# A change to a kernel

A Trainium2 kernel in raw Bass. Each change is traced through the code before it is run; then its result is given, and at the end why.

## The inputs

From the reference program:

~~~python
D_MODEL = 1024
BATCH = 1
SEQ = 256
DEPTH = 2
N_A = DEPTH // 2
N_B = DEPTH - N_A
N_DENSE = (DEPTH + 1) // 2
N_MOE = DEPTH // 2
MEM_LEN = 256
HEAD_DIM = 64
MEM_HEADS = 4
MEM_DIM = MEM_HEADS * HEAD_DIM
MIX_DIM = D_MODEL - MEM_DIM
GLA_HEADS = 4
GLA_DV = MIX_DIM // GLA_HEADS
GLA_DK = GLA_DV // 2
GLA_KDIM = GLA_HEADS * GLA_DK
GLA_GATE_RANK = 16
GLA_GATE_NORM = 16.0
GLA_CHUNK = 64
DIFF_HEADS = MIX_DIM // (2 * HEAD_DIM)
DIFF_VDIM = 2 * HEAD_DIM
Q_BLOCK = 128
ROPE_THETA = 10000.0
FFN_DENSE = 2816
N_EXPERTS = 8
TOP_K = 2
FFN_EXPERT = 3584
MOE_BLOCK = 256
EPS = 1e-6
A_SPLITS = (GLA_KDIM, 2 * GLA_KDIM, 2 * GLA_KDIM + MIX_DIM, 2 * GLA_KDIM + 2 * MIX_DIM,
            2 * GLA_KDIM + 2 * MIX_DIM + GLA_GATE_RANK)
W_IN_A = 2 * GLA_KDIM + 2 * MIX_DIM + GLA_GATE_RANK + MEM_DIM
W_IN_B = MIX_DIM + MEM_DIM
kernel_name = "yoco_gla_diffattn_moe_memory"
_drawn_inputs = setup_inputs
def setup_inputs(seed: int = 0) -> dict:
    key = jax.random.key(seed)
    ks = list(jax.random.split(key, 32))
    it = iter(ks)
    def normal(shape, scale):
        return jax.random.normal(next(it), shape, jnp.float32) * scale
    def w(shape, fan_in):
        return normal(shape, fan_in ** -0.5)
    def gain(shape):
        return 1.0 + normal(shape, 0.02)
    return {
        "x": normal((BATCH, SEQ, D_MODEL), 1.0),
        "mem": normal((BATCH, MEM_LEN, D_MODEL), 1.0),
        "g_mix": gain((DEPTH, D_MODEL)),
        "g_ffn": gain((DEPTH, D_MODEL)),
        "w_mem_kv": w((DEPTH, D_MODEL, 2 * MEM_DIM), D_MODEL),
        "w_out": w((DEPTH, D_MODEL, D_MODEL), D_MODEL),
        "w_in_a": w((N_A, D_MODEL, W_IN_A), D_MODEL),
        "w_gk_up": w((N_A, GLA_GATE_RANK, GLA_KDIM), GLA_GATE_RANK),
        "b_gk": normal((N_A, GLA_KDIM), 0.01),
        "g_gla": gain((N_A, GLA_DV)),
        "g_kv": gain((D_MODEL,)),
        "w_kv": w((D_MODEL, 2 * MIX_DIM), D_MODEL),
        "w_in_b": w((N_B, D_MODEL, W_IN_B), D_MODEL),
        "lambda_q1": normal((N_B, HEAD_DIM), 0.1),
        "lambda_k1": normal((N_B, HEAD_DIM), 0.1),
        "lambda_q2": normal((N_B, HEAD_DIM), 0.1),
        "lambda_k2": normal((N_B, HEAD_DIM), 0.1),
        "g_subln": gain((N_B, DIFF_VDIM)),
        "w_dense_gate": w((N_DENSE, D_MODEL, FFN_DENSE), D_MODEL),
        "w_dense_up": w((N_DENSE, D_MODEL, FFN_DENSE), D_MODEL),
        "w_dense_down": w((N_DENSE, FFN_DENSE, D_MODEL), FFN_DENSE),
        "w_router": w((N_MOE, D_MODEL, N_EXPERTS), D_MODEL),
        "w_exp_gate": w((N_MOE, N_EXPERTS, D_MODEL, FFN_EXPERT), D_MODEL),
        "w_exp_up": w((N_MOE, N_EXPERTS, D_MODEL, FFN_EXPERT), D_MODEL),
        "w_exp_down": w((N_MOE, N_EXPERTS, FFN_EXPERT, D_MODEL), FFN_EXPERT),
        "g_final": gain((D_MODEL,)),
    }
def setup_inputs(seed=0):
    import zlib
    import numpy as np
    out = dict(_drawn_inputs(seed))
    spreads = {}
    factors = {'b_gk': 8.0, 'g_kv': 3.203, 'g_subln': 2.723, 'g_final': 2.809}
    for name, (base, spread) in spreads.items():
        noise = np.random.default_rng([zlib.crc32(name.encode()), seed]).standard_normal(out[name].shape)
        drawn = base * np.exp(spread * noise) if base else spread * noise
        out[name] = __import__('jax').numpy.asarray(drawn.astype(out[name].dtype))
    for name, factor in factors.items():
        out[name] = (out[name] * factor).astype(out[name].dtype)
    return out
~~~

## The kernel

This version passes the check below. Parts that the changes do not touch are left out, as marked.

~~~python
import math
from contextlib import ExitStack
import concourse.bass as bass
from concourse import mybir
F32 = mybir.dt.float32
F32R = mybir.dt.float32r
U32 = mybir.dt.uint32
I32 = mybir.dt.int32
ALU = mybir.AluOpType
ACT = mybir.ActivationFunctionType
AX = mybir.AxisListType
P = 128
D = 1024
S = 256
KT = D // P
TT = S // P
# ... lines 17 to 22 left out
F_DENSE, F_EXP, NE = 2816, 3584, 8
# ... lines 24 to 30 left out
C_ID, C_IOTA, C_STRICT, C_CAUSAL, C_GLA, C_ROPE, C_EPS = 0, 128, 384, 512, 640, 704, 832
C_N = 833
def prefill_slots(w):
    slots, first = [], {}
    def add(stage, src, k0, kt, n0, n):
# ... lines 36 to 50 left out
    def blocks(stage, src, nb):
        for b in range(nb):
            add(stage, src, 0, 4, 512 * b, 512)
            add(stage, src, 4, 4, 512 * b, 512)
    blocks("out_a", w["w_out"][0], 2)
    n = F_DENSE // 256
    for i in range(n + 1):
        if i < n:
            add("dense", w["w_dense_gate"][0], 0, 8, 256 * i, 256)
            add("dense", w["w_dense_up"][0], 0, 8, 256 * i, 256)
        if i > 0:
            add("dense", w["w_dense_down"][0], 2 * (i - 1), 2, 0, D)
    blocks("in_b", w["w_in_b"][0], 2)
    blocks("kv", w["w_kv"], 3)
    for pair in (3, 0, 1, 2):
        add("out_b", w["w_out"][1], 2 * pair, 2, 0, D)
# ... lines 67 to 71 left out
def trunk(nc, x, mem, g_mix, g_ffn, w_mem_kv, w_out, w_in_a, w_gk_up, b_gk, g_gla, g_kv, w_kv, w_in_b,
# ... lines 73 to 77 left out
    NPRE = first["experts"]
    routed_rows = nc.dram_tensor("routed_rows", ((NE + 1) * P, D), F32).ap()
    normed_rows = nc.dram_tensor("normed_rows", (S, D), F32).ap()
    with ExitStack() as ctx:
        def sb(name, shape, dt=F32):
            return ctx.enter_context(nc.sbuf_tensor(name, shape, dt))
        def sem(name):
            return ctx.enter_context(nc.semaphore(name))
        raw = sb("raw", [P, RAW, SLOT])
        ones = sb("ones", [P, P])
        small = sb("small", [P, 136])
        rsc = sb("rsc", [P, 8, TT, NE])
        idx8 = sb("idx8", [P, TT, 8], U32)
        route_gate = sb("route_gate", [P, TT, NE + 1])
        route_rank = sb("route_rank", [P, TT, NE])
# ... lines 93 to 99 left out
        cst = sb("cst", [P, C_N])
        SCATTER_BANKS = (3, 7, 0, 7)
        LAST_BANKS = (3, 7, 0, 1)
        ps = ctx.enter_context(nc.psum_tensor("ps", [P, 8, 512], F32))
# ... lines 104 to 122 left out
        oh = sb("oh", [P, TT, P])
# ... lines 124 to 129 left out
        ident = cst[:, C_ID:C_ID + P]
        cos_sin = cst[:, C_ROPE:C_ROPE + 128].rearrange("p (t c d) -> p t c d", t=TT, c=2)
        eps = cst[:, C_EPS:C_EPS + 1]
        ss, rms, rs = small[:, 0:2], small[:, 2:4], small[:, 4:6]
        nmax, rsum = small[:, 8:14], small[:, 20:26]
        rinv = small[:, 128:136]
        lamc = small[:, 32:40]
        hss, hrms, hrs = small[:, 40:52], small[:, 52:64], small[:, 64:76]
        blend = small[:, 120:123]
        primed = small[0:1, 26:27]
        cur_rank, cur_gate = small[:, 76:78], small[:, 78:80]
        rt = small[:, 80:120]
        gq, gk_, gb, gd = (T[0:GDK, i, :] for i in range(4))
        ge, gf, qi, ki = (T[0:GDK, i, :] for i in range(4, 8))
        state = [T[0:GDK, i, 0:3 * GDV].rearrange("p (n v) -> p n v", n=3) for i in (2, 5)]
        kdT = [T[:, i, 576:768].rearrange("p (t n) -> p t n", t=TT) for i in (2, 5)]
        sT = [T[:, i, 768:1024].rearrange("p (t n) -> p t n", t=TT) for i in (2, 5)]
# ... lines 147 to 160 left out
        top8, fidx, msk, sel1, sel2, row_of, row1, row2 = (rsc[:, i, :, :] for i in range(8))
        gate1, gate2 = top8, fidx
# ... lines 163 to 165 left out
        oh_rs = e_h[:, 0:S].rearrange("p (t n) -> p t n", t=TT)
# ... lines 167 to 176 left out
        slot_used = sem("slot_used")
# ... lines 178 to 226 left out
        router_in = sem("router_in")
        route_turned = sem("route_turned")
        route_act = sem("route_act")
# ... lines 230 to 235 stand in the diff
        top_d = sem("top_d")
        top_e = sem("top_e")
        chosen = sem("chosen")
        ranks = sem("ranks")
# ... lines 240 to 247 left out
        oh_ready = sem("oh_ready")
# ... lines 249 to 263 left out
        dve_step = sem("dve_step")
# ... lines 265 to 324 left out
        def _(sp):
# ... lines 326 to 328 left out
            for s, (src, k0, kt, n0, n) in enumerate(slots):
                if s == 2:
                    sp.dma_start(H[:, 1, :], mem[0, P:2 * P, :]).then_inc(mem_in[1], 16)
                if s == 4:
                    with nc.allow_non_contiguous_dma(reason="the other blocks of the constants"):
                        sp.dma_start(cst[:, C_IOTA:C_N], consts[:, C_IOTA:C_N]).then_inc(const_in, 16)
# ... lines 335 to 341 left out
            def expert_loads(sweep):
                base = NPRE + sweep * NE * PER_EXPERT
                with sp.Fori(0, NE) as e:
                    u = 0
                    for j in range(STEPS + 1):
# ... lines 347 to 355 left out
                        if sweep == 0 and j == 3:
# ... lines 357 to 385 left out
        def _(pool):
# ... lines 387 to 389 left out
            pool.dma_start(gain[:, :], gains[0].to_broadcast([P, D])).then_inc(gain_in, 16)
# ... lines 391 to 393 left out
            pool.dma_start(ggla[:, :], g_gla[0:1, :].to_broadcast([P, GDV])).then_inc(small_in, 16)
            pool.dma_start(gsub[:, :], g_subln[0:1, :].to_broadcast([P, DV])).then_inc(small_in, 16)
            for i, v in enumerate((lambda_q1, lambda_k1, lambda_q2, lambda_k2)):
                pool.dma_start(lam4[:, i, :], v[0:1, :].to_broadcast([P, HEAD_DIM])).then_inc(small_in, 16)
            with nc.allow_non_contiguous_dma(reason="router columns"):
                pool.dma_start(w_r, w_router[0].rearrange("(k p) n -> p k n", p=P)).then_inc(router_in, 16)
            for n, used in zip(range(1, len(gains)), (2, 6, 8, 10, 14)):
# ... lines 401 to 406 left out
                pool.dma_start(gain[:, :], gains[n].to_broadcast([P, D])).then_inc(gain_in, 16)
# ... lines 408 to 414 left out
                    nc.gpsimd.memset(qmT[HEAD_DIM:P, :, :], 0.0).then_inc(q_zero, 1)
            pool_steps = [0]
            def link(ins):
                pool_steps[0] += 1
# ... lines 419 to 424 stand in the diff
            link(nc.gpsimd.tensor_tensor(row_of, row_of, route_rank[:, :, :], ALU.add))
            link(nc.gpsimd.tensor_tensor(row_of, row_of, row1, ALU.add))
            nc.gpsimd.tensor_tensor(row1, row_of, sel1, ALU.mult)
            link(nc.gpsimd.tensor_tensor(row2, row_of, sel2, ALU.mult))
            rows = rsc[:, 6:8, :, :].rearrange("p c t e -> p (c t) e")
# ... lines 430 to 436 stand in the diff
            for t in range(TT):
                pool.dma_start(normed_rows[P * t:P * t + P, :], H[:, t, :]).then_inc(copy_sent, 16)
            pool.wait_ge(zeros_out, 16 * (NE + 1))
            pool.wait_ge(rows_ready, 1)
            for t in range(TT):
                for c in range(2):
                    pool.indirect_dma_start(routed_rows[0:NE * P, :],
                                            bass.IndirectOffsetOnAxis(ap=idx8[:, t, c:c + 1], axis=0), H[:, t, :], None,
# ... lines 445 to 448 left out
        def _(act):
            steps = [0]
            def link(ins):
                steps[0] += 1
                ins.then_inc(act_step, 1)
                act.wait_ge(act_step, steps[0])
            split = [0]
            def split_to(end):
                for s in range(split[0], end):
                    kt, n = slot_shape(s)
                    act.wait_ge(raw_in[s % RAW], 16 * (s // RAW + 1))
                    if s >= SPLIT:
                        act.wait_ge(slot_used, s - SPLIT + 1)
# ... lines 462 to 465 left out
            def turn(tiles=range(TT)):
                n = turns[0]
                for t in tiles:
                    for half in range(2):
                        act.wait_ge(turned, 4 * n + 2 * t + half + 1)
                        nc.scalar.activation(
                            act_hi[:, 4 * half:4 * half + 4, P * t:P * t + P],
                            ps[:, turn_bank(n, t, half), :].rearrange("p (k n) -> p k n", k=4), ACT.Copy).then_inc(turn_hi, 1)
                    turns[0] += t == TT - 1
            def prime(func):
                nc.scalar.activation(primed, ones[0:1, 0:1], func)
            def norm(ready, counts, tile0=None, table=True):
                if table:
                    prime(ACT.Sqrt)
                for t in range(TT):
                    act.wait_ge(ready, counts[t])
                    link(nc.scalar.activation(H[:, t, :], xres[:, t, :], ACT.Square, accum_out=ss[:, t:t + 1]))
                    nc.scalar.activation(rms[:, t:t + 1], ss[:, t:t + 1], ACT.Sqrt, bias=eps, scale=1.0 / D)\
                      .then_inc(rms_ready, 1)
                    if t == 0 and tile0 is not None:
                        tile0()
            def proj(after, dst, src, func=ACT.Copy, ahead=3, scale=1.0):
                split_to(after + ahead)
                act.wait_ge(slot_used, after)
                nc.scalar.activation(dst, src, func, scale=scale).then_inc(proj_out, 1)
            def unit_exp(u):
                nk = unit_keys(u)
                act.wait_ge(u_max, u + 1)
                for i in range(2):
                    c = 2 * (u % 3) + i
                    ins = nc.scalar.activation(sc[:, u % 3, 256 * i:256 * i + nk], unit_scores_bank(u)[:, i, :],
                                               ACT.Exp, bias=nmax[:, c:c + 1], accum_out=rsum[:, c:c + 1])
# ... lines 498 to 520 left out
            act.wait_ge(slot_used, 4)
# ... lines 522 to 536 left out
            nc.scalar.activation(gf, gf, ACT.Exp, scale=-1.0).then_inc(gk_act, 1)
# ... lines 538 to 558 left out
            nc.scalar.activation(ge, gd, ACT.Exp, scale=1.0 / 16).then_inc(gk_act, 1)
            nc.scalar.activation(gf, gd, ACT.Exp, scale=-1.0 / 16).then_inc(gk_act, 1)
# ... lines 561 to 567 left out
            nc.scalar.activation(ge, gb, ACT.Exp, scale=1.0 / 16).then_inc(gk_act, 1)
            act.wait_ge(gk_vec, 5)
            nc.scalar.activation(gf, gd, ACT.Exp, scale=1.0 / 16).then_inc(gk_act, 1)
# ... lines 571 to 604 left out
            for i in range(n_ff + 1):
# ... lines 606 to 608 left out
                if i > 0:
# ... lines 610 to 613 left out
                    if i > 2:
                        act.wait_ge(slot_used, base - 3)
# ... lines 616 to 619 left out
                if i < n_ff:
                    act.wait_ge(slot_used, base + 1)
                    nc.scalar.activation(f_gate, ps[:, i % 2, :], ACT.Silu).then_inc(ff_silu, 1)
# ... lines 623 to 625 left out
            def evacuate(n, t, last_slot, *moves, scale=1.0):
                if t == 0:
                    act.wait_ge(block0_done, n)
                else:
                    act.wait_ge(slot_used, last_slot + 1)
# ... lines 631 to 680 left out
            prime(ACT.Exp)
            act.wait_ge(lam_v, 1)
            nc.scalar.activation(lamc[:, 2:4], lamc[:, 0:2], ACT.Exp).then_inc(lam_a, 1)
# ... lines 684 to 730 left out
            prime(ACT.Sqrt)
# ... lines 732 to 741 left out
            split_to(NPRE)
# ... lines 743 to 752 left out
                  .then_inc(route_act, 1)
            route_rms(0, 6)
            route_copy(0, 0)
# ... lines 756 to 767 stand in the diff
                      .then_inc(xg_h, 1)
            def evacuate_y(i, sweep=0):
                act.wait_ge(slot_used, (i + sweep * NE) * PER_EXPERT + NPRE)
                nc.scalar.activation(y_hi[:, 0:512], ps[:, 5, :], ACT.Copy).then_inc(e_yo, 1)
                nc.scalar.activation(y_hi[:, 512:1024], ps[:, 6, :], ACT.Copy).then_inc(e_yo, 1)
            def experts(sweep):
                done = sweep * NE
                base = NPRE + done * PER_EXPERT
                def split_slots(e, u0, n):
                    for s in range(base + u0, base + u0 + n):
                        act.wait_ge(raw_in[s % RAW], e * (16 * PER_EXPERT // RAW) + 16 * (s // RAW + 1))
                        act.wait_ge(slot_used, e * PER_EXPERT + s - E_SPLIT + 1)
                        nc.scalar.activation(e_whi[:, (s - NPRE) % E_SPLIT, :], raw[:, s % RAW, :], ACT.Copy)\
# ... lines 781 to 785 left out
                def expert(e, last):
                    for j in range(STEPS):
                        split_slots(e, gate_end(j), 2)
                        if j == 0:
                            evacuate_y(e, sweep)
# ... lines 791 to 796 left out
                        act.wait_ge(slot_used, e * PER_EXPERT + base + gate_end(j))
                        nc.scalar.activation(e_h[:, :], ps[:, j % 2, :], ACT.Silu).then_inc(e_silu, 1)
# ... lines 799 to 801 left out
                    hidden(e, STEPS - 1)
                    if not last:
                        split_slots(e, PER_EXPERT + 1, 1)
                        gathered(sweep, e + 1)
# ... lines 806 to 813 stand in the diff
            act.wait_ge(slot_used, NPRE)
            experts(0)
            act.wait_ge(routed, 1)
            over = act.value_load(flag[0:1, 0:1], min_val=0, max_val=S)
            with act.If(over > P):
                evacuate_y(NE)
                experts(1)
                act.wait_ge(slot_used, 2 * NE * PER_EXPERT + NPRE)
            prime(ACT.Sqrt)
            for n in range(2):
                if n == 0:
                    act.wait_ge(last_down, 1)
                else:
                    act.wait_ge(slot_used, NE * PER_EXPERT + NPRE)
# ... lines 828 to 831 left out
        def _(dve):
            steps = [0]
            def link(ins):
                steps[0] += 1
                ins.then_inc(dve_step, 1)
                dve.wait_ge(dve_step, steps[0])
            split = [0]
            def split_to(end):
                for s in range(split[0], end):
                    kt, n = slot_shape(s)
                    dve.wait_ge(hi_ready, s + 1)
                    nc.vector.tensor_tensor(w_lo[:, s % SPLIT, 0:kt * n], raw[:, s % RAW, 0:kt * n],
                                            w_hi[:, s % SPLIT, 0:kt * n].bitcast(F32), ALU.subtract)\
# ... lines 845 to 847 left out
            def turn(tiles=range(TT)):
                n = turns[0]
                for t in tiles:
                    for half in range(2):
                        dve.wait_ge(turn_hi, 4 * n + 2 * t + half + 1)
                        ks = slice(4 * half, 4 * half + 4)
                        nc.vector.tensor_tensor(
                            act_lo[:, ks, P * t:P * t + P], ps[:, turn_bank(n, t, half), :].rearrange("p (k n) -> p k n", k=4),
                            act_hi[:, ks, P * t:P * t + P].bitcast(F32), ALU.subtract).then_inc(turn_lo, 1)
                    turns[0] += t == TT - 1
            norms = [0]
            def norm(signal, streams, new=True, sums=None, tile0=None):
                n = norms[0]
                for t in range(TT):
                    if sums is not None:
                        sums(t)
                    if t == 1 and tile0 is not None:
# ... lines 865 to 867 left out
                    if new:
                        dve.wait_ge(rms_ready, TT * (streams - 1) + t + 1)
                        link(nc.vector.reciprocal(rs[:, t:t + 1], rms[:, t:t + 1]))
                    nc.vector.scalar_tensor_tensor(out=H[:, t, :], in0=xres[:, t, :], scalar=rs[:, t:t + 1],
                                                   in1=gain[:, :], op0=ALU.mult, op1=ALU.mult).then_inc(signal, 1)
                norms[0] += 1
            def residual(t, half, bank):
                xs = xres[:, t, 512 * half:512 * half + 512]
                nc.vector.tensor_tensor(xs, xs, ps[:, bank, :], ALU.add).then_inc(add_done, 1)
            def unit_max(u):
# ... lines 878 to 880 left out
                nc.vector.tensor_reduce(nmax[:, c:c + 2], scores, AX.X, ALU.max, negate=True).then_inc(u_max, 1)
            def unit_prob(u):
# ... lines 883 to 887 left out
                if units[u][0] == "mem":
                    nc.vector.reciprocal(rinv[:, r:r + 2], rsum[:, c:c + 2]).then_inc(u_prob, 1)
                    return
                link(nc.vector.reciprocal(rinv[:, r:r + 2], rsum[:, c:c + 2]))
                link(nc.vector.tensor_scalar(w, rinv[:, r + 1:r + 2], rsum[:, c:c + 1], lamc[:, 5:6],
                                             ALU.mult, ALU.mult))
                nc.vector.scalar_tensor_tensor(out=b0, in0=b1, scalar=w, in1=b0, op0=ALU.mult, op1=ALU.add)\
# ... lines 895 to 910 left out
            nc.vector.memset(ones[:, :], 1.0).then_inc(ones_in, 1)
# ... lines 912 to 925 left out
            nc.vector.tensor_reduce(lamc[:, 0:2], lam4[:, 0:3:2, :], AX.X, ALU.add).then_inc(lam_v, 1)
            dve.wait_ge(gk_act, 4)
            link(nc.vector.scalar_tensor_tensor(out=ge, in0=ge, scalar=0.0, in1=gf, op0=ALU.min, op1=ALU.subtract))
            nc.vector.tensor_tensor_scan(gb, ki, ge, 0.0, ALU.mult, ALU.add).then_inc(gk_vec, 1)
# ... lines 930 to 935 left out
            nc.vector.tensor_tensor(chunks(gd), chunks(gb), at(CHUNK // 2 - 1), ALU.subtract).then_inc(gk_vec, 1)
# ... lines 937 to 958 left out
            nc.vector.tensor_tensor(ki, gk_, gf, ALU.mult).then_inc(gk_vec, 1)
            nc.vector.tensor_tensor(chunks(gd), at(CHUNK - 1), chunks(gb), ALU.subtract).then_inc(gk_vec, 1)
# ... lines 961 to 964 left out
            nc.vector.tensor_tensor(gk_, gk_, gf, ALU.mult).then_inc(gk_vec, 1)
# ... lines 966 to 1029 left out
            dve.wait_ge(slot_used, first["dense"] - 2)
            residual(1, 0, 7)
            split_to(first["dense"] + 1)
            def out_a_sums(t):
                if t == 0:
                    dve.wait_ge(tile0_done, 1)
                else:
                    dve.wait_ge(slot_used, first["dense"])
# ... lines 1038 to 1046 left out
            for i in range(n_ff + 1):
# ... lines 1048 to 1050 left out
                if i > 0:
                    dve.wait_ge(ff_hi, i)
                    nc.vector.tensor_tensor(f_lo[:, (i - 1) % 2, :, :], (ps[:, 0, :] if i == 1 else f_h)
                                            .rearrange("p (m s) -> p m s", m=2),
                                            f_hi[:, (i - 1) % 2, :, :].bitcast(F32), ALU.subtract).then_inc(ff_lo, 1)
                    split_to(base + (3 if i < n_ff - 1 else 4 if i < n_ff else 2))
                if i < n_ff:
                    dve.wait_ge(ff_silu, i + 1)
                    dve.wait_ge(slot_used, base + 2)
                    if i > 0:
                        dve.wait_ge(ff_lo, i)
                    nc.vector.tensor_tensor(f_h, f_gate, ps[:, 2 + i % 2, :], ALU.mult).then_inc(ff_h, 1)
            b, k, o = first["in_b"], first["kv"], first["out_b"]
            def dense_sums(t):
                if t == 0:
                    dve.wait_ge(tile0_done, 2)
                else:
                    dve.wait_ge(slot_used, b)
# ... lines 1069 to 1123 left out
            link(nc.vector.tensor_tensor(lamc[:, 4:5], lamc[:, 3:4], lamc[:, 2:3], ALU.subtract))
            link(nc.vector.tensor_scalar(lamc[:, 5:6], lamc[:, 4:5], -LAMBDA_INIT, None, ALU.add))
            link(nc.vector.tensor_scalar(gsub[:, :], gsub[:, :], 1.0 - LAMBDA_INIT, None, ALU.mult))
# ... lines 1127 to 1134 left out
            for i in range(D0 + 3, U + 1):
# ... lines 1136 to 1139 left out
                if i == D0 + 4:
                    dve.wait_ge(mem_hi, 1)
                    nc.vector.tensor_tensor(act_lo[:, 6:8, :], ps[:, 7, :].rearrange("p (k n) -> p k n", k=2),
                                            act_hi[:, 6:8, :].bitcast(F32), ALU.subtract).then_inc(mem_lo, 1)
                if i == D0 + 6:
                    split_to(o + 3)
            def head_norm(part):
                dve.wait_ge(diff_rms, part + 1)
                hs = HALVES[part]
                link(nc.vector.reciprocal(hrs.rearrange("p (t h) -> p t h", t=TT)[:, :, hs],
                                          hrms.rearrange("p (t h) -> p t h", t=TT)[:, :, hs]))
                for t in range(TT):
                    for h in range(3 * part, 3 * part + 3):
                        ins = nc.vector.scalar_tensor_tensor(out=H[:, t, DV * h:DV * h + DV],
                                                             in0=diff_o[:, t, DV * h:DV * h + DV],
                                                             scalar=hrs[:, DH * t + h:DH * t + h + 1],
                                                             in1=gsub[:, :], op0=ALU.mult, op1=ALU.mult)
                ins.then_inc(heads_out, 1)
            def heads_low(part):
                two, one = heads_bank(part)
                dve.wait_ge(heads_hi, part + 1)
                nc.vector.tensor_tensor(act_lo[:, 3 * part:3 * part + 2, :], two.rearrange("p (h n) -> p h n", h=2),
                                        act_hi[:, 3 * part:3 * part + 2, :].bitcast(F32), ALU.subtract)
                nc.vector.tensor_tensor(act_lo[:, 3 * part + 2, :], one, act_hi[:, 3 * part + 2, :].bitcast(F32),
                                        ALU.subtract).then_inc(heads_lo, 1)
# ... lines 1165 to 1171 left out
            split_to(NPRE)
            def out_b_sums(t, then=None):
                if t == 0:
                    dve.wait_ge(tile0_done, 3)
                else:
                    dve.wait_ge(slot_used, o + 4)
                for half in range(2):
                    residual(t, half, ACC_BANK[t, half])
                    if then is not None:
                        then(t, half)
            def gained(t, half):
                hs = slice(512 * half, 512 * half + 512)
                dve.wait_ge(add_done, 8 + 2 * t + half + 1)
                nc.vector.tensor_tensor(H[:, t, hs], xres[:, t, hs], gain[:, hs], ALU.mult).then_inc(h_ready, 1)
            def rms_inverse(t):
                dve.wait_ge(rms_ready, TT * 3 + t + 1)
                link(nc.vector.reciprocal(rs[:, t:t + 1], rms[:, t:t + 1]))
            lg = rt[:, 8:24].rearrange("p (t e) -> p t e", t=TT)
            def choose(t):
                dve.wait_ge(logits_out, t + 1)
# ... lines 1192 to 1197 stand in the diff
            out_b_sums(0)
            dve.wait_ge(gain_in, 16 * (norms[0] + 1))
            norms[0] += 1
# ... lines 1201 to 1204 left out
            dve.wait_ge(route_turned, 3)
            nc.vector.tensor_copy(route_x[:, 0:4, P:2 * P], ps[:, 2, :].rearrange("p (k n) -> p k n", k=4))\
              .then_inc(route_vec, 1)
# ... lines 1208 to 1222 stand in the diff
                                                op1=ALU.mult))
            link(nc.vector.tensor_scalar(route_rank[:, :, :], route_rank[:, :, :], -1.0, None, ALU.add))
            for t in range(TT):
# ... lines 1226 to 1241 stand in the diff
                    nc.vector.tensor_scalar(oh[:, t, :], cst[:, C_IOTA + P * sweep:C_IOTA + P * sweep + P],
                                            cur_rank[:, t:t + 1], None, ALU.is_equal).then_inc(oh_ready, 1)
            def gathered(sweep, e, halves=range(2)):
                for half in halves:
                    dve.wait_ge(xg_h, sweep * 2 * NE + 2 * e + half + 1)
                    nc.vector.tensor_tensor(xg_lo[:, 4 * half:4 * half + 4, :],
                                            ps[:, 1 + 2 * half, :].rearrange("p (k n) -> p k n", k=4),
                                            xg_hi[:, 4 * half:4 * half + 4, :].bitcast(F32), ALU.subtract)\
                      .then_inc(xg_l, 1)
            def experts(sweep):
                done = sweep * NE
                cd = sweep * (2 * NE + 1)
                def first_one_hot():
                    nc.vector.tensor_copy(cur_rank.rearrange("p (t o) -> p t o", o=1), route_rank[:, :, 0:1])\
                      .then_inc(cur_done, 1)
                    dve.wait_ge(cur_done, cd + 1)
                    one_hot(sweep)
                base = NPRE + done * PER_EXPERT
                def add_tile(i, t):
                    for n in (2 * t, 2 * t + 1):
                        dve.wait_ge(e_comb, (i + sweep * (NE + 1)) * 4 + n + 1)
                        xs = xres[:, t, 512 * (n % 2):512 * (n % 2) + 512]
                        nc.vector.scalar_tensor_tensor(out=xs, in0=ps[:, SCATTER_BANKS[n], :],
                                                       scalar=cur_gate[:, t:t + 1], in1=xs,
                                                       op0=ALU.mult, op1=ALU.add).then_inc(e_add, 1)
                def split_slots(e, u0, n):
                    for s in range(base + u0, base + u0 + n):
                        dve.wait_ge(hi_ready, e * PER_EXPERT + s + 1)
                        r = (s - NPRE) % E_SPLIT
                        nc.vector.tensor_tensor(e_wlo[:, r, :], raw[:, s % RAW, :],
                                                e_whi[:, r, :].bitcast(F32), ALU.subtract).then_inc(lo_ready, 1)
                def remainder_y(i):
                    for n in range(2):
                        ns = slice(512 * n, 512 * n + 512)
                        dve.wait_ge(e_yo, 2 * (i + sweep * (NE + 1)) + n + 1)
                        nc.vector.tensor_tensor(y_lo[:, ns], ps[:, 5 + n, :], y_hi[:, ns].bitcast(F32), ALU.subtract)\
                          .then_inc(e_ylo, 1)
                def hidden(e, j):
                    dve.wait_ge(e_hi, (e + done) * STEPS + j + 1)
                    nc.vector.tensor_tensor(h_lo[j % 2], ps[:, 4, :].rearrange("p (m n) -> p m n", m=4),
                                            h_hi[j % 2].bitcast(F32), ALU.subtract).then_inc(e_lo, 1)
                def column(table, e):
                    return table[:, :, e:e + 1] if isinstance(e, int) else table[:, :, bass.ds(e, 1)]
                def expert(e, last):
                    for j in range(STEPS):
# ... lines 1287 to 1292 stand in the diff
                            nc.vector.tensor_copy(cur_rank.rearrange("p (t o) -> p t o", o=1),
                                                  column(route_rank, e + 1)).then_inc(cur_done, 1)
                            dve.wait_ge(cur_done, 2 * e + cd + 3)
                            one_hot(sweep)
# ... lines 1297 to 1303 left out
                        dve.wait_ge(slot_used, e * PER_EXPERT + base + gate_end(j) + 2)
                        nc.vector.tensor_tensor(e_h[:, :], e_h[:, :], ps[:, 2 + j % 2, :], ALU.mult).then_inc(e_hr, 1)
                        if j == 0:
                            dve.wait_ge(cur_done, 2 * e + cd + 2)
# ... lines 1308 to 1311 left out
                    if not last:
                        split_slots(e, PER_EXPERT + 1, 1)
                        gathered(sweep, e + 1)
                if sweep == 0:
                    split_slots(0, 0, 1)
# ... lines 1317 to 1324 stand in the diff
                    gathered(sweep, 0)
                with dve.Fori(0, NE - 1) as e:
                    expert(e, False)
                expert(NE - 1, True)
                return cd, remainder_y, add_tile
            cd, remainder_y, add_tile = experts(0)
# ... lines 1331 to 1333 left out
            with dve.If(over > P):
                remainder_y(NE)
                nc.vector.tensor_copy(last_gates, route_gate[:, :, NE:NE + 1]).then_inc(cur_done, 1)
                dve.wait_ge(cur_done, cd + 2 * NE + 1)
# ... lines 1338 to 1341 left out
            nc.vector.tensor_copy(last_gates, route_gate[:, :, NE:NE + 1]).then_inc(last_gate, 1)
            for n in range(2):
                ns = slice(512 * n, 512 * n + 512)
                dve.wait_ge(last_yo, n + 1)
                nc.vector.tensor_tensor(y_lo[:, ns], ps[:, 5 + n, :], y_hi[:, ns].bitcast(F32), ALU.subtract)\
                  .then_inc(last_ylo, 1)
            dve.wait_ge(last_gate, 1)
            for n in range(2):
                for t in range(TT):
                    dve.wait_ge(last_comb, 2 * n + t + 1)
                    xs = xres[:, t, 512 * n:512 * n + 512]
                    nc.vector.scalar_tensor_tensor(out=xs, in0=ps[:, LAST_BANKS[2 * t + n], :], scalar=cur_gate[:, t:t + 1],
                                                   in1=xs, op0=ALU.mult, op1=ALU.add).then_inc(last_add, 1)
            dve.wait_ge(gain_in, 16 * (norms[0] + 1))
            for t in range(TT):
                dve.wait_ge(rms_ready, TT * 4 + t + 1)
                link(nc.vector.reciprocal(rs[:, t:t + 1], rms[:, t:t + 1]))
                for hs in ((slice(0, D),) if t == 0 else (slice(0, 512), slice(512, D))):
                    nc.vector.scalar_tensor_tensor(out=H[:, t, hs], in0=xres[:, t, hs], scalar=rs[:, t:t + 1],
                                                   in1=gain[:, hs], op0=ALU.mult, op1=ALU.mult).then_inc(out_ready, 1)
        @block.tensor
        def _(pe):
# ... lines 1364 to 1399 left out
            def mark(ins):
                ins.then_inc(slot_used, 1)
            def halves(b):
# ... lines 1403 to 1483 left out
            def half_block(held, bank, t, i, turn_no, first_tile=block0_done):
# ... lines 1485 to 1493 left out
                if t == TT - 1:
                    ins.then_inc(slot_used, 1)
                elif i == 1:
                    ins.then_inc(first_tile, 1)
            def narrow_block(held, reg, t):
# ... lines 1499 to 1504 left out
                if t == TT - 1:
                    ins.then_inc(slot_used, 1)
# ... lines 1507 to 1755 left out
            def memory_out(t, w):
                for kk in range(2):
                    ins = out_product(6 + kk, t, w, kk)
                if t == TT - 1:
                    ins.then_inc(slot_used, 1)
# ... lines 1761 to 1828 left out
            route_logits(1, 0)
            pe.wait_ge(route_act, 3)
            route_logits(1, 1)
# ... lines 1832 to 1846 stand in the diff
            def experts(sweep):
                done = sweep * NE
                base = NPRE + done * PER_EXPERT
                n_oh = sweep * 2 * NE
                if sweep:
                    pe.wait_ge(oh_ready, n_oh + 2)
                    pe.wait_ge(e_add, 4 * (NE + 1))
# ... lines 1854 to 1861 stand in the diff
                            pe.wait_ge(e_ylo, 2 * (i + sweep * (NE + 1)) + n + 1)
                        elif n == 1:
                            pe.wait_ge(e_add, 4 * (i + sweep * (NE + 1)) + 2)
                        dst, sel, ns = ps[:, SCATTER_BANKS[2 * t + n], :], ohT[:, P * t:P * t + P], slice(512 * n, 512 * n + 512)
# ... lines 1866 to 1870 left out
                def product(e, u0, bank, first=False):
                    for half in range(2):
# ... lines 1873 to 1879 left out
                        ins.then_inc(slot_used, 1)
# ... lines 1881 to 1892 left out
                def down(e, j, u0, parts=range(2)):
                    pe.wait_ge(e_lo, (e + done) * STEPS + j + 1)
                    for half in parts:
# ... lines 1896 to 1902 left out
                        ins.then_inc(slot_used, 1)
                def last_slot(e, j, u):
# ... lines 1905 to 1913 left out
                    ins.then_inc(slot_used, 1)
                def expert(e, last):
                    for j in range(STEPS):
                        if j == 2:
                            pe.wait_ge(e_add, (e + sweep * (NE + 1)) * 4 + 4)
# ... lines 1919 to 1923 left out
                        if j == 2:
                            pe.wait_ge(oh_ready, 2 * e + n_oh + 2)
                            for t in range(TT):
                                ins = nc.tensor.transpose(ps[:, 7, P * t:P * t + P], oh[:, t, :], ident)
                            ins.then_inc(oh_turned, 1)
                        product(e, gate_end(j), ps[:, 2 + j % 2, :])
                        if j == 0:
                            if sweep == 0:
# ... lines 1932 to 1937 left out
                    if not last and sweep == 0:
                        turn_rows(e)
                    elif not last:
                        pe.wait_ge(oh_ready, 2 * e + n_oh + 4)
                        gather(oh)
# ... lines 1943 to 1973 left out
    half = HEAD_DIM // 2
# ... lines 1975 to 2000 left out
~~~

## The check

Each version is built for the chip and then run in the instruction-level simulator with its race detector on. The run must end, and the outputs must be finite and agree with the reference within bounds. A version can fail by a data race, a semaphore race, a deadlock, NaN or inf, wrong values, a read of memory that it has not written, or a refusal by the build. The simulator fills memory that was never written with NaN and refuses most reads of bytes that still belong to an earlier tile.

## Change 1, to the kernel above

~~~diff
--- before.py
+++ after.py
@@ -230,6 +230,8 @@
         route_vec = sem("route_vec")
         totals = sem("totals")
         ranked = sem("ranked")
+        gate_inverse = sem("gate_inverse")
+        gated = sem("gated")
         oh_rs_ready = sem("oh_rs_ready")
         h_scaled = sem("h_scaled")
         pool_step = sem("pool_step")
@@ -419,6 +421,9 @@
                 ins.then_inc(pool_step, 1)
                 pool.wait_ge(pool_step, pool_steps[0])
             pool.wait_ge(ranked, 1)
+            for t in range(TT):
+                nc.gpsimd.tensor_scalar(oh[:, t, :], cst[:, C_IOTA:C_IOTA + P], route_rank[:, t, 0:1], None, ALU.is_equal)\
+                  .then_inc(oh_ready, 1)
             iota8 = cst[:, C_IOTA:C_IOTA + NE].rearrange("p (o e) -> p o e", o=1).to_broadcast([P, TT, NE])
             nc.gpsimd.tensor_scalar(row1, route_rank[:, :, :], P - 0.5, 1.0e6, ALU.is_gt, ALU.mult)
             link(nc.gpsimd.tensor_scalar(row_of, iota8, float(P), None, ALU.mult))
@@ -430,7 +435,15 @@
             for n in (4, 2, 1):
                 link(nc.gpsimd.tensor_tensor(rows[:, :, 0:n], rows[:, :, 0:n], rows[:, :, n:2 * n], ALU.add))
             nc.gpsimd.tensor_copy(idx8[:, :, 0:2], rsc[:, 6:8, :, 0].rearrange("p c t -> p t c")).then_inc(rows_ready, 1)
+            def per_token(column):
+                return column.rearrange("p (t o) -> p t o", o=1).to_broadcast([P, TT, NE])
+            pool.wait_ge(gate_inverse, 1)
+            nc.gpsimd.tensor_tensor(gate1, sel1, per_token(rt[:, 4:6]), ALU.mult)
+            link(nc.gpsimd.tensor_tensor(rt[:, 6:8], rt[:, 2:4], rt[:, 4:6], ALU.mult))
+            link(nc.gpsimd.tensor_tensor(gate2, sel2, per_token(rt[:, 6:8]), ALU.mult))
+            nc.gpsimd.tensor_tensor(route_gate[:, :, 1:NE + 1], gate1, gate2, ALU.add).then_inc(gated, 1)
             pool.wait_ge(disp, 2)
+            pool.wait_ge(slot_used, NPRE + 8)
             for t in range(TT):
                 nc.gpsimd.tensor_scalar(H[:, t, :], H[:, t, :], rs[:, t:t + 1], None, ALU.mult).then_inc(h_scaled, 1)
             pool.wait_ge(h_scaled, TT)
@@ -756,12 +769,13 @@
             route_copy(0, 1)
             route_rms(1, 4)
             route_copy(1, 1)
-            prime(ACT.Exp)
             def choice_exp():
+                prime(ACT.Exp)
                 act.wait_ge(top_d, 1)
                 nc.scalar.activation(rt[:, 2:4], rt[:, 0:2], ACT.Exp).then_inc(top_e, 1)
-            def gathered(sweep, e):
-                for half in range(2):
+                prime(ACT.Silu)
+            def gathered(sweep, e, halves=range(2)):
+                for half in halves:
                     act.wait_ge(disp, sweep * 2 * NE + 2 * e + half + 1)
                     nc.scalar.activation(xg_hi[:, 4 * half:4 * half + 4, :],
                                          ps[:, 1 + 2 * half, :].rearrange("p (k n) -> p k n", k=4), ACT.Copy)\
@@ -806,8 +820,9 @@
                 split_slots(0, 0, 1)
                 if sweep == 0:
                     choice_exp()
+                gathered(sweep, 0, range(0, 1))
                 split_slots(0, 1, 1)
-                gathered(sweep, 0)
+                gathered(sweep, 0, range(1, 2))
                 with act.Fori(0, NE - 1) as e:
                     expert(e, False)
                 expert(NE - 1, True)
@@ -1192,6 +1207,10 @@
                 link(nc.vector.tensor_scalar(lg[:, t, :], ps[:, 6 + t, 0:NE], rs[:, t:t + 1], None, ALU.mult))
                 link(nc.vector.max(top8[:, t, :], lg[:, t, :]))
                 link(nc.vector.max_index(idx8[:, t, :], top8[:, t, :], lg[:, t, :]))
+                link(nc.vector.tensor_copy(fidx[:, t, 0:2], idx8[:, t, 0:2]))
+                link(nc.vector.tensor_scalar(sel1[:, t, :], cst[:, C_IOTA:C_IOTA + NE], fidx[:, t, 0:1], None, ALU.is_equal))
+                nc.vector.scalar_tensor_tensor(out=msk[:, t, :], in0=cst[:, C_IOTA:C_IOTA + NE], scalar=fidx[:, t, 1:2],
+                                               in1=sel1[:, t, :], op0=ALU.is_equal, op1=ALU.add).then_inc(chosen, 1)
             nc.vector.memset(route_gate[:, :, :], 0.0)
             nc.vector.memset(flag[:, :], 0)
             link(nc.vector.memset(ohT[:, :].bitcast(F32), 0.0))
@@ -1208,15 +1227,10 @@
             rms_inverse(1)
             choose(0)
             choose(1)
-            link(nc.vector.tensor_copy(fidx, idx8[:, :, :]))
-            def per_token(column):
-                return column.rearrange("p (t o) -> p t o", o=1).to_broadcast([P, TT, NE])
-            iota8 = cst[:, C_IOTA:C_IOTA + NE].rearrange("p (o e) -> p o e", o=1).to_broadcast([P, TT, NE])
-            nc.vector.tensor_tensor(sel1, iota8, fidx[:, :, 0:1].to_broadcast([P, TT, NE]), ALU.is_equal)
-            link(nc.vector.tensor_tensor(sel2, iota8, fidx[:, :, 1:2].to_broadcast([P, TT, NE]), ALU.is_equal))
-            nc.vector.tensor_tensor(msk, sel1, sel2, ALU.add).then_inc(chosen, 1)
             nc.vector.tensor_tensor(rt[:, 0:2], top8[:, :, 1], top8[:, :, 0], ALU.subtract).then_inc(top_d, 1)
-            dve.wait_ge(top_d, 1)
+            for t in range(TT):
+                ins = nc.vector.tensor_tensor(sel2[:, t, :], msk[:, t, :], sel1[:, t, :], ALU.subtract)
+            link(ins)
             dve.wait_ge(ranks, 1)
             cnt = ps[:, 6, 0:TT * NE].rearrange("p (t e) -> p t e", t=TT)
             link(nc.vector.scalar_tensor_tensor(out=route_rank[:, :, :], in0=cnt, scalar=1.0, in1=msk, op0=ALU.add,
@@ -1226,16 +1240,12 @@
                 nc.vector.tensor_scalar(oh_rs[:, t, :], cst[:, C_IOTA:C_IOTA + P], route_rank[:, t, 0:1], rs[:, t:t + 1],
                                         ALU.is_equal, ALU.mult).then_inc(oh_rs_ready, 1)
             nc.vector.memset(rt[:, 30:31], 0.0).then_inc(ranked, 1)
-            def choice_gates():
+            def choice_inverse():
                 dve.wait_ge(top_e, 1)
                 link(nc.vector.tensor_scalar(rt[:, 4:6], rt[:, 2:4], 1.0, None, ALU.add))
-                link(nc.vector.reciprocal(rt[:, 4:6], rt[:, 4:6]))
-                link(nc.vector.tensor_tensor(rt[:, 6:8], rt[:, 2:4], rt[:, 4:6], ALU.mult))
-                nc.vector.tensor_tensor(gate1, sel1, per_token(rt[:, 4:6]), ALU.mult)
-                link(nc.vector.tensor_tensor(gate2, sel2, per_token(rt[:, 6:8]), ALU.mult))
-                link(nc.vector.tensor_tensor(route_gate[:, :, 1:NE + 1], gate1, gate2, ALU.add))
+                nc.vector.reciprocal(rt[:, 4:6], rt[:, 4:6]).then_inc(gate_inverse, 1)
                 dve.wait_ge(totals, 1)
-                link(nc.vector.tensor_reduce(rt[:, 24:25], ps[:, 7, 0:NE], AX.X, ALU.max))
+                link(nc.vector.tensor_reduce(rt[:, 24:25], ps[:, 0, 0:NE], AX.X, ALU.max))
                 nc.vector.tensor_copy(flag[0:1, 0:1], rt[0:1, 24:25]).then_inc(routed, 1)
             def one_hot(sweep):
                 for t in range(TT):
@@ -1287,6 +1297,7 @@
                         split_slots(e, gate_end(j), 2)
                         if j == 0:
                             remainder_y(e)
+                            dve.wait_ge(gated, 1)
                             nc.vector.tensor_copy(cur_gate.rearrange("p (t o) -> p t o", o=1),
                                                   column(route_gate, e)).then_inc(cur_done, 1)
                         if j == 3 and not last:
@@ -1317,8 +1328,7 @@
                     gathered(sweep, 0, range(0, 1))
                     split_slots(0, 1, 1)
                     gathered(sweep, 0, range(1, 2))
-                    choice_gates()
-                    first_one_hot()
+                    choice_inverse()
                 else:
                     first_one_hot()
                     split_slots(0, 0, 2)
@@ -1832,15 +1842,18 @@
             strict = cst[:, C_STRICT:C_STRICT + P]
             pe.wait_ge(chosen, 1)
             nc.tensor.matmul(ps[:, 6, 0:NE], strict, msk[:, 0, :], start=True, stop=True)
-            nc.tensor.matmul(ps[:, 6, NE:2 * NE], strict, msk[:, 1, :], start=True, stop=False)
-            nc.tensor.matmul(ps[:, 6, NE:2 * NE], ones[:, :], msk[:, 0, :], start=False, stop=True).then_inc(ranks, 1)
-            nc.tensor.matmul(ps[:, 7, 0:NE], ones[:, :], msk[:, 0, :], start=True, stop=False)
-            nc.tensor.matmul(ps[:, 7, 0:NE], ones[:, :], msk[:, 1, :], start=False, stop=True).then_inc(totals, 1)
-            def gather(select):
+            nc.tensor.matmul(ps[:, 6, NE:2 * NE], ones[:, :], msk[:, 0, :], start=True, stop=False)
+            nc.tensor.matmul(ps[:, 0, 0:NE], ones[:, :], msk[:, 0, :], start=True, stop=False)
+            pe.wait_ge(chosen, 2)
+            nc.tensor.matmul(ps[:, 6, NE:2 * NE], strict, msk[:, 1, :], start=False, stop=True).then_inc(ranks, 1)
+            nc.tensor.matmul(ps[:, 0, 0:NE], ones[:, :], msk[:, 1, :], start=False, stop=True).then_inc(totals, 1)
+            def gather(select, ready=None):
                 for half in range(2):
                     for k in range(4):
                         c = P * (4 * half + k)
                         for t in range(TT):
+                            if ready is not None and half == 0 and k == 0:
+                                pe.wait_ge(ready, t + 1)
                             ins = nc.tensor.matmul(ps[:, 1 + 2 * half, P * k:P * k + P], H[:, t, c:c + P], select[:, t, :],
                                                    start=(t == 0), stop=(t == TT - 1))
                     ins.then_inc(disp, 1)
@@ -1854,8 +1867,7 @@
                     pe.wait_ge(copy_back, 16 * TT)
                     gather(oh)
                 else:
-                    pe.wait_ge(oh_rs_ready, TT)
-                    gather(oh_rs)
+                    gather(oh_rs, oh_rs_ready)
                 def scatter(i, t):
                     for n in range(2):
                         if t == 0:
~~~

### Trace

1. The hunks in order.
 - Semaphores: `gate_inverse` and `gated` are added.
 - Pool, after `ranked`: two `tensor_scalar` write `oh[:, t, :]`, each raising `oh_ready`.
 - Pool, after `rows_ready`: gates go into `gate1`, `gate2`, `rt[:, 6:8]` and `route_gate`, raising `gated`. A wait `slot_used >= NPRE + 8` precedes the scaling of `H`.
 - ACT: `prime(ACT.Exp)` moves into `choice_exp`, where `prime(ACT.Silu)` is added; `gathered` takes `halves`; the start of `experts` interleaves halves and slots.
 - DVE `choose(t)`: writes `fidx`, `sel1`, `msk` per tile and raises `chosen` per tile.
 - DVE after `choose`: old selection code goes; `sel2 = msk - sel1`.
 - DVE `choice_gates` becomes `choice_inverse`; the totals are read from PSUM bank 0, not 7.
 - DVE `expert`: `wait_ge(gated, 1)` before the `cur_gate` copy.
 - DVE `experts`, sweep 0: `first_one_hot()` is gone.
 - PE: rank matmuls reordered, totals moved to `ps[:, 0, 0:NE]`; `gather` waits on `oh_rs_ready` tile by tile.

2. New Pool operands. `oh`, `cst`, `route_rank`, `sel1`, `rt` and `rsc` slices are SBUF, so the Trainium skill's ban on GpSimd touching PSUM is kept. `route_rank` is finished by a linked DVE operation before `ranked`. `sel1` and `sel2` are linked too. These reads have a writer.

3. Does Pool overwrite `top8` (`gate1`) or `fidx` (`gate2`) while DVE reads them? The last DVE read of `top8` raises `top_d`; ACT waits on it and raises `top_e`; DVE waits on that before `gate_inverse`; Pool waits on `gate_inverse`. `fidx` is last read in `choose`, whose `msk` writes raise `chosen`; PE waits for 2, then raises `ranks`, which DVE awaits before `ranked`. Both close. The unlinked `gate1` product and the final sum touch the same partitions, core by core, with the `gate2` link between; `pool_step` is cumulative on an in-order queue.

4. Rank matmuls. At `chosen >= 1`, tile 0's logits in bank 6 have been read, since `choose(0)` links them before `msk`. PE writes bank 6 columns 0:8, then opens columns 8:16 with `ones` × `msk[:, 0]`, `start=True`. That clears the bank's bits but not the data of columns 0:8, a finished group. At `chosen >= 2` the second product accumulates. The sum is the old one in another order. DVE may meanwhile read bank 7 in `choose(1)`, and the totals no longer use it. The values close.

5. Totals in bank 0. The group opens at `chosen >= 1` and ends with `.then_inc(totals, 1)`. The reader is
 `dve.wait_ge(totals, 1)`
 `link(nc.vector.tensor_reduce(rt[:, 24:25], ps[:, 0, 0:NE], AX.X, ALU.max))`
 Write before read is ordered by `totals`. Who writes bank 0 next?

6. The next writer of bank 0. ACT's expert loop has `act.wait_ge(slot_used, e * PER_EXPERT + base + gate_end(j))` followed by `activation(e_h[:, :], ps[:, j % 2, :], ACT.Silu)`. For e = 0, j = 0 that is bank 0, so the first expert's gate product writes the whole of `ps[:, 0, :]`. The up product goes to `ps[:, 2 + j % 2, :]` from `u0 = gate_end(j)`, after it. Hence gate product (0, 0) overwrites columns 0:8 of the totals.

7. Is that product ordered after the DVE reduce? The DVE order in sweep 0 is `split_slots(0, 0, 1)`, `gathered` half 0 (`xg_l` = 1), `split_slots(0, 1, 1)`, `gathered` half 1 (`xg_l` = 2), then `choice_inverse()`. The gate product needs slots 0 and 1 and the two halves of `xg`, all signalled before `choice_inverse` starts. The reduce raises only `dve_step`; the following copy raises `routed`, whose printed waiter after the experts is on ACT, for the branch. Most of the body of `product` is left out, as is the gate product's call.

8. Could a later DVE signal hold the gate product back? The candidates after the reduce include `lo_ready` for slots from `gate_end(0)`, `e_ylo` from `remainder_y`, and `e_add`. The first belongs to the up product, the second to the scatter. `pe.wait_ge(e_add, ...)` in `expert` is under `if j == 2`. The initial `oh_ready` count now comes from Pool and is tied to `ranked`, not to the reduce. In the opposite direction, DVE reaches the reduce after waits on `top_e`, `totals` and its own links; none follows the gate product. On the printed lines a PE write and a DVE read of bank 0 are unordered both ways.

9. Did the old bank have this trouble? Bank 7 is next written by the `j == 2` transposes, behind `oh_ready`, or by a scatter behind `e_ylo`. Both DVE signals then came after `choice_gates`. The move lost that order. The Trainium skill's PSUM page says a TensorE write and a VectorE read in one bank and quadrant collide without arbitration, even at different columns.

10. `gather(oh_rs, oh_rs_ready)`: in half 0, k = 0, tile 0 waits 1 and tile 1 waits 2. Later products follow in PE order, after both waits. The new Pool write of `oh` is read by PE only behind `oh_ready >= 2`, matching two Pool increments. At e = 0, j = 3, DVE rewrites `oh`; the left-out lines may hold its wait.

11. `cur_done` after removing `first_one_hot()`. Formerly its copy gave 1, the gate copy of expert e gave 2e + 2, and the rank copy gave 2e + 3, which agrees exactly with `2 * e + cd + 2` and `2 * e + cd + 3`. With cd = 0, the first gate copy now gives 1. Then at e = 0, j = 0, DVE meets `dve.wait_ge(cur_done, 2 * e + cd + 2)`, that is 2. The next increment is the j = 3 rank copy, further down the same DVE queue. No added line raises `cur_done`; the passing count leaves no room for a hidden increment. DVE would stop there for ever.

12. Which is met first? DVE runs `choice_inverse()` before it enters `expert(0)`, and the up-product wait precedes the blocked line. The gate product starts from `xg_l` signals that precede the reduce. The bank 0 conflict is therefore reached before the `cur_done` wait.

13. `slot_used >= NPRE + 8` on Pool is behind the gates, so it cannot withhold `gated`; PE's first slots need nothing from the scaled `H`. No further cycle is found there.

14. Weighing. Two faults stand: the unordered bank 0 write and read, and the `cur_done` count one short. The hang is certain from printed lines; the race rests on the left-out `product` having no wait on a later DVE signal, which the surrounding lines make very likely, and it comes earlier in the run. The forecast is a data race on PSUM bank 0, with a hang at DVE's first expert behind it.

Verdict before the run: it fails with a data race (chance of passing: 3 in 100).

### Result

The version failed with a data race.

~~~text
RaceCondition: Single-core race (core 0)
READ(rsc) without proper synchronization with prior op WRITE(rsc) which is DVE instruction #367, but this READ is only synchronized with DVE instructions through #366.
Prior Instruction I-3166 : DVE TensorScalarPtr wait:S[dve_step]>=81 out=[dt.float32@rsc_set+40:[[128, 128], [1, 8]]] in=[dt.float32@cst_set+128:[[833, 128], [1, 8]], dt.float32@rsc_set+25:[[128, 128], [1, 1]], dt.float32@rsc_set+56:[[128, 128], [1, 8]]] op0=AluOpType.is_equal reverse0=False op1=AluOpType.add reverse1=False apply_transpose=False is_tensor_scalar_addr=False is_scalar_tensor_tensor=True is_tensor_tensor_scan=False negate_second_output=False  update:S[chosen]++1
Current Instruction I-3169 : DVE TensorTensor out=[dt.float32@rsc_set+72:[[128, 128], [1, 8]]] in=[dt.float32@rsc_set+40:[[128, 128], [1, 8]], dt.float32@rsc_set+56:[[128, 128], [1, 8]]] op=AluOpType.subtract  update:S[dve_step]++1
~~~

## Trying a fix

The trace missed this fault. Both instructions in the message are on DVE. `I-3166`, DVE #367, writes `msk` of tile 1 (`rsc` column 40) and raises `chosen`. `I-3169` reads column 40 to form `sel2` (column 72), while DVE has waited only through #366. The new loop `sel2 = msk - sel1` has no wait before it; tile 0 is covered by the links of `choose(1)`. The change also deleted `dve.wait_ge(top_d, 1)`. The read needs `chosen` at 2. Steps 6 to 8 and 11 name two more faults: the bank 0 reduce must precede `oh_rs_ready`, which starts PE's gather, and `cur_done` lacks its first increment. That reduce can supply both. The new `prime(ACT.Silu)` likewise rewrites `primed` with no wait since `prime(ACT.Exp)`; a wait on `top_e` orders them.

~~~diff
--- before.py
+++ after.py
@@ -774,4 +774,5 @@
                 act.wait_ge(top_d, 1)
                 nc.scalar.activation(rt[:, 2:4], rt[:, 0:2], ACT.Exp).then_inc(top_e, 1)
+                act.wait_ge(top_e, 1)
                 prime(ACT.Silu)
             def gathered(sweep, e, halves=range(2)):
@@ -1229,8 +1230,12 @@
             choose(1)
             nc.vector.tensor_tensor(rt[:, 0:2], top8[:, :, 1], top8[:, :, 0], ALU.subtract).then_inc(top_d, 1)
+            dve.wait_ge(chosen, 2)
             for t in range(TT):
                 ins = nc.vector.tensor_tensor(sel2[:, t, :], msk[:, t, :], sel1[:, t, :], ALU.subtract)
             link(ins)
             dve.wait_ge(ranks, 1)
+            dve.wait_ge(totals, 1)
+            nc.vector.tensor_reduce(rt[:, 24:25], ps[:, 0, 0:NE], AX.X, ALU.max).then_inc(cur_done, 1)
+            dve.wait_ge(cur_done, 1)
             cnt = ps[:, 6, 0:TT * NE].rearrange("p (t e) -> p t e", t=TT)
             link(nc.vector.scalar_tensor_tensor(out=route_rank[:, :, :], in0=cnt, scalar=1.0, in1=msk, op0=ALU.add,
@@ -1245,6 +1250,4 @@
                 link(nc.vector.tensor_scalar(rt[:, 4:6], rt[:, 2:4], 1.0, None, ALU.add))
                 nc.vector.reciprocal(rt[:, 4:6], rt[:, 4:6]).then_inc(gate_inverse, 1)
-                dve.wait_ge(totals, 1)
-                link(nc.vector.tensor_reduce(rt[:, 24:25], ps[:, 0, 0:NE], AX.X, ALU.max))
                 nc.vector.tensor_copy(flag[0:1, 0:1], rt[0:1, 24:25]).then_inc(routed, 1)
             def one_hot(sweep):
~~~

The wait for `chosen` at 2 covers both `msk` writes. The reduce now ends before DVE raises `oh_rs_ready`, so every expert product on PE follows it. It brings `cur_done` to 1, the gate copy to 2 and the rank copy to 3, as the waits ask; after sweep 0 and `last_gates` the count is 17. PE needs only `chosen` to raise `totals`, so no cycle appears. Left-out uses of bank 0 or `rt[:, 24:25]` remain the chief risk. Chance of passing: 77 in 100.

The patched version passed the check.

The run confirms the patch as a whole, which was not run on a chip. It cures the `msk` read; the bank 0, `cur_done` and `primed` hunks were not tested alone. "no wait since `prime(ACT.Exp)`" is false: `act.wait_ge(top_d, 1)` stands between, though it does not cover that write. "must precede `oh_rs_ready`" is too strong: preceding the first gate product is enough. The rank computation on DVE now also waits for `totals` and for the reduce.

## Why change 1 failed

The deciding rule, from the message and the Trainium skill's VectorE page, is that queue order does not make a same-engine read-after-write safe. That page also measures one intervening DVE op as enough in its cases; two stand here, so harm on a chip is unclear.

Before the change, `sel2` was computed from `iota8` and `fidx`, and `fidx` was linked. No DVE line read `msk` until after the waits on `top_d` and `ranks`, and PE raised `ranks` only behind `chosen`.

The trace in hindsight. The outcome was reached by a wrong cause: the trace blamed bank 0 and never tested DVE's own read of `msk`, though step 1 listed `sel2 = msk - sel1`.

- Step 14, "Two faults stand": the count leaves out the `msk` read, the one fault that the check reported.
- Step 14 forecasts bank 0 as the race, and step 12 orders only bank 0 against `cur_done`; the reported pair is earlier in DVE's order than both, before `ranks`.

The check stopped before it could report on bank 0 or `cur_done`, and the patched version mends both, so no run showed either as a failure. The `cur_done` count in step 11 follows from printed lines; the bank 0 finding in step 7 rested on the left-out `product`. A move of `prime` calls was listed, but the two rewrites of `primed` were never examined.

To carry over. When a new VectorE instruction reads what an earlier VectorE instruction wrote, or a change deletes a wait between two such instructions, check that some wait or an explicit drain between them covers the write. A wait may be on the write's own increment, on that of a later VectorE instruction, or on another engine's signal that follows the write. Raising a semaphore such as `chosen` orders nothing on DVE until DVE waits on it or on something that follows it.
